# A change to a kernel

A Trainium2 kernel in raw Bass. Each change is traced through the code before it is run; then its result is given, and at the end why.

## The inputs

From the reference program:

~~~python
D_MODEL = 1024
BATCH = 1
SEQ = 256
DEPTH = 2
N_MIXERS = 2
N_RET_LAYERS = (DEPTH + 1) // 2
N_MLA_LAYERS = DEPTH // 2
DN_ALPHA = (2.0 * DEPTH) ** 0.25
DN_BETA = (8.0 * DEPTH) ** -0.25
LN_EPS = 1e-5
ROPE_BASE = 10000.0
RET_HEADS = 4
RET_DK = D_MODEL // RET_HEADS
RET_DV = 2 * RET_DK
RET_HK = RET_HEADS * RET_DK
RET_HV = RET_HEADS * RET_DV
RET_IN = 2 * RET_HK + 2 * RET_HV
RET_CHUNK = 128
MLA_HEADS = 8
MLA_NOPE = 128
MLA_ROPE = 64
MLA_VDIM = 128
MLA_Q_RANK = 384
MLA_KV_RANK = 256
MLA_IN = MLA_Q_RANK + MLA_KV_RANK + MLA_ROPE
MLA_QBLOCK = 128
PEER_HEADS = 8
PEER_NKEYS = 128
PEER_EXPERTS = PEER_NKEYS * PEER_NKEYS
PEER_DKEY = 256
PEER_HALF = PEER_DKEY // 2
PEER_TOPK = 16
PEER_TOKEN_BLOCK = 128
DEPTH_2 = 1
CHUNK = 64
QBLK = 128
MEM_LEN = 256
EPS = 1e-6
POOL_WIDTH = D_MODEL // 4
POOL_GROUPS = 4
POOL_GDIM = POOL_WIDTH // POOL_GROUPS
POOL_WINDOWS = (2, 4, 8, 16)
RWKV_WIDTH = D_MODEL // 4
RWKV_HEAD = 64
RWKV_HEADS = RWKV_WIDTH // RWKV_HEAD
def setup_inputs(seed=0):
    out = dict(first_inputs(seed))
    for name, value in second_inputs(seed + 1).items():
        if name != "x":
            out[name + "_2"] = value
    return out
def setup_inputs(seed=0):
    import zlib
    import numpy as np
    out = dict(_drawn_inputs(seed))
    spreads = {}
    factors = {'ret_gn_g': 8.0,
     'ret_gn_b': 7.889,
     'mla_q_norm': 8.0,
     'mla_kv_norm': 8.0,
     'mix_norm_g_2': 2.836,
     'pool_scale_2': 7.436,
     'rwkv_w2_2': 7.55,
     'rwkv_a0_2': 5.796,
     'rwkv_k_k_2': 6.921,
     'rwkv_k_a_2': 4.163,
     'rwkv_ln_w_2': 8.0,
     'rwkv_ln_b_2': 8.0,
     'diff_q_norm_2': 6.175,
     'diff_k_norm_2': 6.185,
     'diff_lk1_2': 4.37,
     'diff_lk2_2': 4.976,
     'diff_subln_2': 5.862,
     'xa_norm_g_2': 8.0,
     'mem_norm_g_2': 8.0,
     'xa_q_norm_2': 8.0,
     'xa_k_norm_2': 8.0,
     'ffn_norm_g_2': 12.47,
     'ffn_conv_b_2': 17.614}
    for name, (base, spread) in spreads.items():
        noise = np.random.default_rng([zlib.crc32(name.encode()), seed]).standard_normal(out[name].shape)
        drawn = base * np.exp(spread * noise) if base else spread * noise
        out[name] = __import__('jax').numpy.asarray(drawn.astype(out[name].dtype))
    for name, factor in factors.items():
        out[name] = (out[name] * factor).astype(out[name].dtype)
    return out
~~~

## The kernel

This version passes the check below. Parts that the changes do not touch are left out, as marked.

~~~python
from contextlib import ExitStack
import numpy as np
import concourse.bass as bass
from concourse import mybir
F32 = mybir.dt.float32
F32R = mybir.dt.float32r
I32 = mybir.dt.int32
U32 = mybir.dt.uint32
ALU = mybir.AluOpType
ACT = mybir.ActivationFunctionType
AX = mybir.AxisListType.X
P = 128
T = 256
TB = T // P
# ... lines 15 to 52 left out
PHASES = ("retention", "peer0", "mla", "peer1", "mixers", "cross", "ffn")
def rows(name, layer, k_tiles, c0, cols):
    return [(name, layer, k * P, P, ((c0, cols),)) for k in range(k_tiles)]
def weight_plan(phases):
    plan = []
    for phase in phases:
        if phase == "retention":
# ... lines 60 to 76 left out
        if phase == "mixers":
# ... lines 78 to 82 left out
        if phase == "cross":
            for n, w in enumerate(("xa_wk_2", "xa_wv_2", "xa_wq_2", "xa_wo_2")):
                plan.append((w, rows(w, 0, KD, 0, D)))
        if phase == "ffn":
# ... lines 87 to 92 left out
def constants():
# ... lines 94 to 109 left out
    for g, w in enumerate(POOL_WINDOWS):
# ... lines 111 to 114 left out
    before = np.concatenate([s < t, s <= t], 1).astype(np.float32)
# ... lines 116 to 139 left out
class Last:
    def __init__(self, step):
        self.step, self.counts, self.last = step, {}, None
    def next(self):
        return self.mark(self.step)
    def mark(self, sem, by=1):
        n = self.counts.setdefault(id(sem), Count())
        self.last = (sem, n.up(by))
        return sem, by
    def set(self, sem, n):
        self.counts[id(sem)] = Count(n)
        self.last = (sem, n)
# ... lines 152 to 155 left out
        self.of = {}
# ... lines 157 to 161 left out
class Memory:
    def __init__(self, base, start, size):
        self.base, self.at, self.end = base, start, start + size
    def take(self, *dims, parts=P):
        n = int(np.prod(dims))
        assert self.at + n <= self.end, ("SBUF", dims, self.at, self.end)
        v = self.base[0:parts, self.at:self.at + n]
        self.at += n
# ... lines 170 to 173 left out
def bcast(ap, axis, n):
    v = ap.unsqueeze(axis)
    return v.broadcast_to([*v.shape[:axis], n, *v.shape[axis + 1:]])
def build(nc, x, out, phases=PHASES):
    ctx = ExitStack()
    with ctx:
        def sem(name):
            return ctx.enter_context(nc.semaphore(name))
        ARENA = 32768
        LASTING = TB * D + 2 * P + RING * SLOT + 3072 + 3 * T + 640
        sb = ctx.enter_context(nc.sbuf_tensor("sb", [P, LASTING + ARENA], F32))
# ... lines 185 to 189 left out
        pair_at = lasting.at
        pair = lasting.take(3072)
        routes_at = lasting.at
        routes = lasting.take(3, T)
        stats = lasting.take(4, 2, 6)
        mv = lasting.take(2, 2)
        var8 = lasting.take(8, 2)
        rstd = lasting.take(16)
# ... lines 198 to 206 left out
        psum = ctx.enter_context(nc.psum_tensor("psum", [P, 8, BANK], F32))
        def ps(b0, n, parts=P):
            return psum[0:parts, b0:b0 + n, :].rearrange("p a b -> p (a b)")
        ring_loaded = [sem(f"ring_loaded{n}") for n in range(RING)]
        chunks_done = sem("chunks_done")
        psum_for_vec, psum_for_act = sem("psum_for_vec"), sem("psum_for_act")
        vec_served, act_served = sem("vec_served"), sem("act_served")
        vec_for_act, act_for_vec = sem("vec_for_act"), sem("act_for_vec")
        vec_for_pe, act_for_pe = sem("vec_for_pe"), sem("act_for_pe")
        vec_step, act_step = sem("vec_step"), sem("act_step")
        onehots_made, onehots_used = sem("onehots_made"), sem("onehots_used")
        gates_placed, routes_ready = sem("gates_placed"), sem("routes_ready")
# ... lines 219 to 225 stand in the diff
        begin, end, n_chunks = {}, {}, 0
        for key, chunks in plan:
            begin[key] = n_chunks
            n_chunks += len(chunks)
            end[key] = n_chunks
        chunk_size = {begin[key] + i: (k, sum(w for _, w in runs))
                      for key, chunks in plan for i, (_, _, _, k, runs) in enumerate(chunks)}
        hi_count, tile_count, split_count = {}, {}, {}
        for key, chunks in plan:
            if key not in WHOLE:
                mine = tile_count if key.startswith("peer") and key.endswith(("_u", "_v")) else hi_count
                for n in range(begin[key], end[key]):
                    split_count[n] = len(split_count) + 1
                    mine[n] = len(mine) + 1
        def whole(name):
# ... lines 241 to 256 stand in the diff
            if phase == "retention":
                a["qT"], a["kT"] = m.take(8, T), m.take(8, T)
                a["v"], a["g"] = m.take(TB, RET_HV), m.take(TB, RET_HV)
                a["y"] = m.take(TB, RET_HV)
                a["decay"] = m.take(4, TB * T)
                a["s"] = m.take(4, TB, T)
                a["tmp"] = m.take(2, 4, T)
                a["gn"] = m.take(2, RET_HV)
                a["ahead"] = m.take(2, TB * T)
                a["cos"], a["sin"] = m.take(T), m.take(T)
                a["posi"], a["ang"], a["turn"] = m.take(T), m.take(T), m.take(T)
                a["lg"] = m.take(8)
                a["freq"] = m.take(1)
                a["yT"] = a["v"].rearrange("p a b -> p (a b)").rearrange("p (k t) -> p k t", t=T)
                param(phase, a["posi"].bitcast(I32), everywhere(x["positions"][0]))
                param(phase, a["freq"], x["c_ret_freq"])
                param(phase, a["ahead"].rearrange("p a b -> p (a b)"), x["c_ahead"])
                param(phase, a["lg"], everywhere(whole("ret_log1m_decay")))
                param(phase, a["gn"][:, 0, :], everywhere(x["ret_gn_g"][0]))
                param(phase, a["gn"][:, 1, :], everywhere(x["ret_gn_b"][0]))
                norm_params(phase, m.take(2, D), "ln_mix_g", "ln_mix_b", 0)
            if phase.startswith("peer"):
# ... lines 279 to 282 left out
                late = Memory(sb, up.at, 8192)
# ... lines 284 to 293 left out
            if phase == "mla":
# ... lines 295 to 303 left out
                a["gain"] = m.take(Q_RANK + KV_RANK)
                param(phase, a["freq"], x["c_mla_freq"])
                param(phase, a["posi"].bitcast(I32), x["positions_cols"])
                param(phase, a["gain"][:, 0:Q_RANK], everywhere(x["mla_q_norm"][0]))
                param(phase, a["gain"][:, Q_RANK:], everywhere(x["mla_kv_norm"][0]))
                norm_params(phase, m.take(2, D), "ln_mix_g", "ln_mix_b", 1)
            if phase == "mixers":
# ... lines 311 to 316 left out
                late = Memory(sb, m.at, 2048)
                a["alibi"] = m.take(TB, 4, T)
                a["bt"], a["kt"] = late.take(*U, parts=C), late.take(*U, parts=C)
                late = Memory(sb, m.at, 2048)
# ... lines 321 to 324 left out
                a["sq"] = Memory(sb, m.at, D).take(2, 2 * T, parts=C)
# ... lines 326 to 335 left out
                late = Memory(sb, m.at, 2048)
                a["hn"] = m.take(TB, D)
                a["kk2"], a["kx"] = late.take(NH, T, parts=C), late.take(NH, T, parts=C)
                a["d"] = a["kk2"]
                late = Memory(sb, late.at - 2048, 2048)
                a["Tm"], a["TmT"] = late.take(*U, parts=C), late.take(*U, parts=C)
                late = Memory(sb, late.at - 2048, 2048)
                a["o"], a["osq"] = late.take(TB, 4, P), late.take(TB, 4, P)
                late = Memory(sb, m.at, 4112)
                a["z"] = m.take(16, T + 1, parts=C)
                a["lw"], a["L"], a["Pd"], a["Pp"] = (late.take(NH, T, parts=C) for _ in range(4))
                late = Memory(sb, late.at - 4096, 4096)
                a["tm"] = late.take(4, *U, parts=C)
                late, zm_at = Memory(sb, m.at, 4096), m.at
# ... lines 350 to 352 left out
                late = Memory(sb, late.at - 4096, 4096)
                a["rs"] = late.take(2, 8, T, parts=C)
                late = Memory(sb, m.at, 2048)
                a["ar"] = m.take(UN, 2, C, parts=C)
                a["pT"] = late.take(4, TB, T)
                late = Memory(sb, m.at, 4096)
# ... lines 359 to 362 left out
                late = Memory(sb, late.at - 3072, 3072)
# ... lines 364 to 367 left out
                param(phase, a["pool"].rearrange("p a b c -> p (a b c)"), x["c_pool"])
                param(phase, a["masks"], x["c_rwkv"])
                param(phase, a["pool_scale"], x["pool_scale_cols"])
                param(phase, a["pool_w"], x["pool_w_2"][0].rearrange("g c d -> c g d"))
                param(phase, a["w2"], x["rwkv_w2_2"][0])
                param(phase, a["a2"], x["rwkv_a2_2"][0])
                param(phase, a["g2"], x["rwkv_g2_2"][0].rearrange("(s p) c -> p s c", p=C))
                param(phase, a["ln"][:, 0, :], everywhere(x["rwkv_ln_w_2"][0], C))
                param(phase, a["ln"][:, 1, :], everywhere(x["rwkv_ln_b_2"][0], C))
                param(phase, a["channels"], x["channel_cols"])
                for i, name in enumerate(("diff_lq1_2", "diff_lk1_2", "diff_lq2_2", "diff_lk2_2")):
                    param(phase, a["lq"][:, i % 2, i // 2, :], everywhere(x[name][0]))
                param(phase, misc[:, 0:P], everywhere(x["diff_subln_2"][0]))
            if phase == "cross":
                a["mem"], a["mn"], a["hn"] = m.take(TB, D), m.take(TB, D), m.take(TB, D)
# ... lines 383 to 385 left out
                a["gain"] = m.take(2, XD)
                param(phase, a["mem"], x["mem_2"][0].rearrange("(b p) d -> p b d", p=P))
                a["norm"] = a["v"]
                param(phase, a["norm"][:, 0, :], everywhere(x["mem_norm_g_2"][0]))
                param(phase, a["norm"][:, 1, :], everywhere(x["xa_norm_g_2"][0]))
                param(phase, a["gain"][:, 0, :], everywhere(x["xa_k_norm_2"][0]))
                param(phase, a["gain"][:, 1, :], everywhere(x["xa_q_norm_2"][0]))
            if phase == "ffn":
                a["hn"], a["hid"] = m.take(TB, D), m.take(FF_TILES, T)
# ... lines 395 to 399 left out
                param(phase, a["taps_bias"], x["conv_cols"])
        gates_before, experts_before = {}, {}
        for n, phase in enumerate(p for p in phases if p.startswith("peer")):
# ... lines 403 to 407 left out
        def gp_less_j(gp, phase):
            base = gates_before[phase]
            gp.wait_ge(routes_ready, 1 + base // (2 * GROUPS))
            def group(t, upper, half):
                if upper or not isinstance(t, int):
                    gp.wait_ge(j_onehots, t + (base + upper * GROUPS - 1))
                gp.tensor_tensor(less_j[:, half], bcast(iota, 1, 4), bcast(routes[:, 1, bass.ds(t * 4, 4)], 2, P),
                                 ALU.subtract).then_inc(j_less, 1)
# ... lines 416 to 422 left out
        def _(sync):
# ... lines 424 to 430 left out
            def load(n, k, src):
# ... lines 432 to 436 left out
                dst = ring[0:k, n % RING, 0:cols]
                if len(src.shape) == 3:
                    dst = dst.rearrange("p (a b) -> p a b", a=src.shape[1])
                sync.dma_start(dst, src).then_inc(ring_loaded[n % RING], 16)
# ... lines 441 to 453 left out
                    load(n + r, P, src[r])
                with sync.Fori(1, NK // RING) as it:
                    for r in range(RING):
                        sync.wait_ge(chunk_split, it * RING + (split_count[n + r] - RING))
                        sync.dma_start(ring[:, (n + r) % RING, :], src[it * RING + r]).then_inc(ring_loaded[(n + r) % RING], 16)
                n += NK
            sync.wait_ge(phase_done, len(phases))
            for tb in range(TB):
                sync.dma_start(out[0, tb * P:(tb + 1) * P, :], h[:, tb, :]).then_inc(stored, 16)
            sync.wait_ge(stored, 16 * TB)
        @block.gpsimd
        def _(gp):
# ... lines 466 to 475 stand in the diff
            to_pe, act_to_pe = Count(), Count()
            def hold(bs):
                for who, served in banks.served.items():
                    owed = [banks.of[b][1] for b in bs if b in banks.of and banks.of[b][0] is served]
                    if owed:
                        pe.wait_ge(served, max(owed))
            def arrived(n):
                if n in split_count:
                    pe.wait_ge(chunk_split, split_count[n])
                else:
                    pe.wait_ge(ring_loaded[n % RING], 16 * (n // RING + 1))
            def parts(n):
                return ring_hi[:, n % SPLIT, :], ring_lo[:, n % SPLIT, :]
            def passes(o, a, b, first, last):
                for i, (p, q) in enumerate(((0, 0), (0, 1), (1, 0))):
# ... lines 491 to 493 left out
            def panel(key, lhs, form, b0, tiles, fed=None):
                kk = end[key] - begin[key]
                for k in range(kk):
                    if fed is not None and k >= fed and k % 4 == 0:
# ... lines 498 to 529 left out
            def stream_T(n, src=None):
                if src is not None:
                    pe.wait_ge(vec_for_pe, to_pe.up())
                elif n:
                    pe.wait_ge(phase_done, n)
                else:
                    pe.wait_ge(input_loaded, 64)
                src = h if src is None else src
# ... lines 538 to 544 left out
            def pe_retention(a):
                for n, who in enumerate("vvaaaa"):
# ... lines 547 to 586 left out
            def pe_peer(phase, a):
# ... lines 588 to 607 left out
                def hidden(n, split, i, buf, fresh=False):
# ... lines 609 to 612 left out
                    for k in range(KD):
                        for w, (p, q) in enumerate(((0, 0), (0, 1), (1, 0))):
# ... lines 615 to 652 left out
                def output(n, split, i, buf, first=False, last=False):
# ... lines 654 to 656 left out
                    for tb in range(TB):
                        for c in range(2):
                            for w, (p, q) in enumerate(((0, 0), (0, 1), (1, 0))):
# ... lines 660 to 766 left out
            def pe_mixers(a):
# ... lines 768 to 795 left out
                for w, (wt, slot) in enumerate((("w2", 12), ("a2", 13))):
# ... lines 797 to 826 left out
                for w, src in enumerate(("bt", "kt")):
# ... lines 828 to 897 left out
                for c in range(NC_):
# ... lines 899 to 902 left out
                    if c < NC_ - 1:
# ... lines 904 to 906 left out
                        for i, (lhs, rhs) in enumerate(terms):
# ... lines 908 to 953 left out
            def pe_cross(a):
                pe.wait_ge(vec_for_pe, to_pe.up())
                hold(range(4, 8))
                wait_all(transpose_in(lambda k, tb: a["mn"][:, tb, k * P:(k + 1) * P], KD, b0=4))
# ... lines 958 to 966 left out
                stream_T(0, a["hn"])
# ... lines 968 to 1005 left out
            for n, phase in enumerate(phases):
                if phase in ("mixers", "ffn"):
                    stream_T(n, A[phase]["hn"])
                elif phase != "cross":
                    stream_T(n)
                if phase == "retention":
                    pe_retention(A[phase])
                if phase == "mla":
                    pe_mla(A[phase])
                if phase == "mixers":
                    pe_mixers(A[phase])
                if phase == "cross":
                    pe_cross(A[phase])
                if phase == "ffn":
                    pe_ffn(A[phase])
                if phase.startswith("peer"):
                    pe_peer(phase, A[phase])
        @block.vector
        def _(vec):
            own = Last(vec_step)
            psum_v, from_act = Count(), Count()
            def done():
                vec.wait_ge(*own.last)
# ... lines 1029 to 1031 left out
            def lower(slot, part, count, k=P, wide=SLOT):
                vec.tensor_tensor(ring_lo[0:k, part, 0:wide], ring[0:k, slot, 0:wide], ring_hi[0:k, part, 0:wide].bitcast(F32),
                                  ALU.subtract).then_inc(chunk_split, 1)
# ... lines 1035 to 1053 left out
                split_to(end[key] + SPLIT)
                vec.wait_ge(chunks_done, end[key])
            def ln_stream(key, b0, phase):
                flat, norm = h.rearrange("p a b -> p (a b)"), A[phase]["norm"]
                panel_done(key)
                vec.scalar_tensor_tensor(flat, flat, ALPHA, ps(b0, 4), ALU.mult, ALU.add).then_inc(*own.mark(vec_served))
                done()
                for tb in range(TB):
                    for c in range(2):
                        vec.bn_stats(stats[:, 2 * tb + c, 0, :], h[:, tb, c * BANK:(c + 1) * BANK]).then_inc(*own.next())
                done()
                for tb in range(TB):
                    vec.bn_aggr(mv[:, tb, :], stats[:, 2 * tb:2 * tb + 2, 0, :]).then_inc(*own.next())
# ... lines 1067 to 1083 stand in the diff
                vec.tensor_copy(dst.rearrange("p a b -> p (a b)"), ps(b0, 2)).then_inc(*own.mark(vec_served))
            def take_split(hi, lo, b0, nb, wide=None):
                hi, lo = (v.rearrange("p a b -> p (a b)") for v in (hi, lo))
                src = ps(b0, nb)[:, 0:wide or nb * BANK]
                round_to(hi, src).then_inc(*own.next())
                done()
                vec.tensor_tensor(lo, src, hi.bitcast(F32), ALU.subtract).then_inc(*own.mark(vec_served))
                done()
            def feed(key, src, first=0):
                for k in range(first, end[key] - begin[key], 4):
                    if k >= KD:
                        split_to(begin[key] + k - 2)
# ... lines 1096 to 1100 left out
                    vec.tensor_tensor(lo, src[:, k:k + w, :], hi.bitcast(F32), ALU.subtract).then_inc(*own.mark(vec_for_pe))
                    done()
            def take_matrix(dst, b0=0):
                for i in range(2):
                    vec.wait_ge(psum_for_vec, psum_v.up())
                    take_split(dst[:, 0, 4 * i:4 * i + 4, :], dst[:, 1, 4 * i:4 * i + 4, :], b0 + 2 * i, 2)
            def reduced(dst, ang, turn, quarter):
# ... lines 1108 to 1113 left out
                vec.scalar_tensor_tensor(dst, turn, -TWO_PI_HI, ang, ALU.mult, ALU.add).then_inc(*own.next())
                done()
                vec.scalar_tensor_tensor(dst, turn, -TWO_PI_LO, dst, ALU.mult, ALU.add).then_inc(*own.next())
                done()
                if quarter:
                    vec.tensor_scalar(dst, dst, float(np.pi / 2), None, ALU.add).then_inc(*own.next())
                    done()
                vec.tensor_scalar(dst, dst, PI_IN, -PI_IN, ALU.min, ALU.max).then_inc(*own.next())
                done()
            def vec_retention(a, phase):
                split_to(2)
                vec.wait_ge(params_loaded, loads[phase])
# ... lines 1126 to 1142 left out
                cos, sin = bcast(a["cos"], 1, RET_HEADS), bcast(a["sin"], 1, RET_HEADS)
                for w, (dst, b0) in enumerate(((a["qT"], 4), (a["kT"], 0))):
                    panel_done(f"ret_in{w}")
                    src = ps(b0, 4).rearrange("p (h two t) -> p h two t", two=2, t=T)
                    to = dst.rearrange("p (h two) t -> p h two t", two=2)
# ... lines 1148 to 1152 left out
                    vec.tensor_tensor(to[:, :, 0, :], t1, t2, ALU.subtract).then_inc(*own.next())
# ... lines 1154 to 1163 left out
                for tb in range(TB):
# ... lines 1165 to 1171 left out
                    r = rstd[:, 4 * tb:4 * tb + 4]
# ... lines 1173 to 1176 left out
                    for hd in range(RET_HEADS):
                        vec.tensor_scalar(a["y"][:, tb, hd * BANK:(hd + 1) * BANK], ps(4 * tb + hd, 1),
                                          var8[:, 4 * tb + hd, 0:1], r[:, hd:hd + 1], ALU.subtract, ALU.mult).then_inc(*own.next())
                    done()
                    y = a["y"][:, tb, :]
                    vec.tensor_tensor(y, y, a["gn"][:, 0, :], ALU.mult).then_inc(*own.next())
                    done()
                    vec.tensor_tensor(y, y, a["gn"][:, 1, :], ALU.add).then_inc(*own.next())
                    done()
                    vec.tensor_tensor(y, y, a["g"][:, tb, :], ALU.mult).then_inc(*own.mark(vec_served))
                    done()
                for i in range(4):
                    from_psum()
                    if i < 2:
                        take_split(hT[:, 0, 4 * i:4 * i + 4, :], hT[:, 1, 4 * i:4 * i + 4, :], 2 * i, 2)
                    else:
                        vec.tensor_copy(a["yT"][:, 4 * i:4 * i + 4, :].rearrange("p a b -> p (a b)"), ps(2 * i, 2)).then_inc(*served())
# ... lines 1194 to 1200 stand in the diff
                done()
                for tb in range(TB):
                    vec.bn_aggr(mv[:, tb, :], stats[:, 2 * tb:2 * tb + 2, 0, :]).then_inc(*own.next())
                done()
                r = rstd[:, 0:TB]
# ... lines 1206 to 1217 stand in the diff
                flat = h.rearrange("p a b -> p (a b)")
                panel_done(key)
                vec.tensor_tensor(flat, flat, ps(b0, 4), ALU.add).then_inc(*own.mark(vec_served))
                done()
                vec.tensor_copy(misc[:, 511:512], iota[:, 0:1]).then_inc(*own.mark(phase_done))
                done()
            def softmax(src, p, top, total, last):
                rows_ = p.rearrange("p b h k -> p (b h) k")
                vec.tensor_reduce(top, src, AX, ALU.max).then_inc(*own.next())
                done()
                vec.tensor_tensor(rows_, src, bcast(top, 2, T), ALU.subtract).then_inc(*own.mark(vec_for_act))
                vec.wait_ge(act_for_vec, from_act.up())
# ... lines 1230 to 1233 left out
                vec.tensor_tensor(rows_, rows_, bcast(total, 2, T), ALU.mult).then_inc(*last())
# ... lines 1235 to 1245 left out
            def vec_mla(a, phase):
                half = ROPE // 2
                vec.wait_ge(params_loaded, loads[phase])
# ... lines 1249 to 1257 left out
                c, r = a["c"], rstd[:, 0:4]
# ... lines 1259 to 1271 left out
                for tb in range(TB):
                    for i, s in enumerate((slice(0, Q_RANK), slice(Q_RANK, Q_RANK + KV_RANK))):
                        vec.scalar_tensor_tensor(c[:, tb, s], c[:, tb, s], r[:, 2 * i + tb:2 * i + tb + 1], a["gain"][:, s],
                                                 ALU.mult, ALU.mult).then_inc(*own.next())
                def rotate(x1, x2, o1, o2, cos, sin, t):
# ... lines 1277 to 1281 left out
                    vec.tensor_tensor(o1, t[0], t[1], ALU.subtract).then_inc(*own.next())
# ... lines 1283 to 1290 left out
                for i in range(2):
# ... lines 1292 to 1295 left out
                    rotate(q[:, :, :, 0:half], q[:, :, :, half:], to[:, :, :, 0:half], to[:, :, :, half:],
                           bcast(a["cos"], 2, 4), bcast(a["sin"], 2, 4),
# ... lines 1298 to 1305 left out
                    softmax(ps(0, 4).rearrange("p (r k) -> p r k", k=T), a["p"], top8, sum8, served)
                    take_turned(a["pT"].rearrange("p h k t -> p (h k) t")[:, 0:4, :], 4)
                    from_psum()
                    take_split(hT[:, 0, 4 * i:4 * i + 4, :], hT[:, 1, 4 * i:4 * i + 4, :], 0, 2)
                ln_stream("mla_out", 4, phase)
            def vec_mixers(a):
                cols, zm = a["cols"], a["zm"]
                def col(i):
                    return bcast(cols[:, i, :], 2, T)
                def u3(v):
                    return v.rearrange("p h (c t) -> p (h c) t", c=NC_)
                def flat(v):
                    return v.rearrange("p a b -> p (a b)")
                vec.memset(a["z"][:, :, 0:1], 0.0).then_inc(*own.next())
                vec.memset(a["ones"], 1.0).then_inc(*own.next())
                vec.memset(a["pool_pairs"], 0.0).then_inc(*own.next())
                done()
                for i in range(2):
                    vec.tensor_copy(a["pool_pairs"].rearrange("p (g two) s c -> p g two s c", two=2)[:, :, i, i, :],
                                    a["pool_w"].rearrange("p (g two) c -> p g two c", two=2)[:, :, i, :]).then_inc(*own.next())
                split_to(end["slots1"] + SPLIT)
                vec.wait_ge(act_for_vec, from_act.up())
                done()
                vec.tensor_tensor(zm, a["z"][:, :, 0:T], a["z"][:, :, 1:T + 1], ALU.subtract).then_inc(*own.next())
                more(6, "slots3")
                done()
                vec.tensor_tensor(zm, zm, bcast(a["mu"], 2, T), ALU.mult).then_inc(*own.next())
                more(6, "slots3")
                done()
                vec.tensor_tensor(zm, zm, a["z"][:, :, 1:T + 1], ALU.add).then_inc(*own.mark(vec_for_act))
                split_to(end["pool_in"] + SPLIT)
                done()
# ... lines 1338 to 1340 left out
                vec.tensor_tensor(a["poolT"], ps(2, 1).rearrange("p (i t) -> p i t", t=T), bcast(a["pool_scale"], 2, T),
# ... lines 1342 to 1345 left out
                vec.tensor_tensor(hT[:, 1, 0:2, :], a["poolT"], hT[:, 0, 0:2, :].bitcast(F32), ALU.subtract).then_inc(*own.next())
# ... lines 1347 to 1354 left out
                vec.tensor_tensor(a["Pp"], a["L"], a["lw"], ALU.subtract).then_inc(*own.mark(vec_for_act))
# ... lines 1356 to 1388 left out
                for i, name in enumerate(("mab", "mak")):
                    from_psum()
                    vec.tensor_tensor(a[name], ps(4 * i, 4, C).rearrange("p (u t) -> p u t", u=UN),
                                      bcast(a["masks"][:, 0:2 * C], 1, UN), ALU.mult).then_inc(*served())
                done()
                idc = bcast(ident[0:C, 0:C], 1, UN)
                def units(b0):
                    return ps(b0, 2, C).rearrange("p (u c) -> p u c", u=UN)
                for b in range(LEVELS):
                    vec.tensor_tensor(a["aoff"], a["mab"][:, :, 0:C], bcast(a["masks"][:, (2 + b) * C:(3 + b) * C], 1, UN),
# ... lines 1399 to 1434 left out
                for c in range(NC_ - 1):
                    from_psum()
                    vec.tensor_tensor(a["S"][:, c], ps(2 + c, 1, C)[:, 0:NH * C].rearrange("p (h v) -> p h v", h=NH),
                                      bcast(pend[:, :, c], 2, C), ALU.mult).then_inc(*served())
                from_psum()
                y, ysq, mean, var = a["y"], a["ysq"], rstd[0:C, :], misc[0:C, 288:304]
# ... lines 1441 to 1444 left out
                vec.tensor_tensor(y, units(0), bcast(mean, 2, C), ALU.subtract).then_inc(*own.next())
# ... lines 1446 to 1451 left out
                vec.tensor_tensor(y, y, bcast(var, 2, C), ALU.mult).then_inc(*own.next())
# ... lines 1453 to 1455 left out
                for i, op in enumerate((ALU.mult, ALU.add)):
                    for hd in range(NH):
                        vec.tensor_tensor(y4[:, hd], y4[:, hd], bcast(a["ln"][:, i, hd * C:(hd + 1) * C], 1, NC_), op).then_inc(*own.next())
# ... lines 1459 to 1473 left out
                vec.tensor_tensor(lam[:, 2:3], lam[:, 1:2], lam[:, 0:1], ALU.subtract).then_inc(*own.next())
                done()
                vec.tensor_scalar(lam[:, 2:3], lam[:, 2:3], -LAMBDA_INIT, None, ALU.add).then_inc(*own.next())
                vec.wait_ge(alibi_loaded, 16)
# ... lines 1478 to 1491 left out
                vec.tensor_copy(o, ps(0, 2).rearrange("p (r v) -> p r v", v=P)).then_inc(*own.next())
                done()
                vec.tensor_tensor(osq, o, o, ALU.mult).then_inc(*own.next())
                done()
                vec.tensor_reduce(sum8, osq, AX, ALU.add).then_inc(*own.next())
                done()
                rooted(sum8, 1.0 / P, RMS_EPS)
                vec.tensor_tensor(o, o, bcast(sum8, 2, P), ALU.mult).then_inc(*own.next())
                done()
                vec.scalar_tensor_tensor(o, o, 1.0 - LAMBDA_INIT, bcast(misc[:, 0:P], 1, 8), ALU.mult, ALU.mult).then_inc(*served())
                from_psum()
                take_split(hT[:, 0, 4:8, :], hT[:, 1, 4:8, :], 2, 2)
# ... lines 1504 to 1511 stand in the diff
                    ahead = {"xa_wk_2": "xa_wv_2"}.get(key, key)
                    d8, s8 = (v.rearrange("p b (h e) -> p (b h) e", h=XH) for v in (dst, a["sq"]))
                    vec.tensor_copy(d8, ps(b0, 4).rearrange("p (r e) -> p r e", e=XD)).then_inc(*own.next())
                    more(1, ahead)
                    done()
                    vec.tensor_tensor(s8, d8, d8, ALU.mult).then_inc(*own.next())
                    more(1, ahead)
                    done()
                    vec.tensor_reduce(sum8, s8, AX, ALU.add).then_inc(*own.next())
                    done()
                    rooted(sum8, 1.0 / XD, RMS_EPS)
                    vec.tensor_tensor(d8, d8, bcast(sum8, 2, XD), ALU.mult).then_inc(*own.next())
                    more(1, ahead)
                    done()
                    vec.tensor_tensor(d8, d8, bcast(gain, 1, 8), ALU.mult).then_inc(*served())
                head_norm("xa_wk_2", 0, a["k"], a["gain"][:, 0, :])
                split_to(end["xa_wv_2"] + SPLIT)
                take_turned(a["kT"][:, 0:4, :], 0)
                take_matrix(hT)
                head_norm("xa_wq_2", 4, a["q"], a["gain"][:, 1, :])
                take_turned(a["qT"][:, 0:4, :], 0)
                from_psum()
                softmax(ps(4, 4).rearrange("p (r k) -> p r k", k=T), a["p"], top8, sum8, served)
                take_turned(a["pT"].rearrange("p h k t -> p (h k) t")[:, 0:4, :], 0)
                from_psum()
                take_split(hT[:, 0], hT[:, 1], 4, 4)
                add_stream("xa_wo_2", 0)
            def vec_ffn(a):
                for n in range(6):
                    b0, w = 4 * ((n + 1) % 2), min(4, FF_TILES - 4 * n)
                    panel_done(f"up{n}")
                    ahead = f"up{min(n + 1, 5)}"
                    v = ps(b0, 4).rearrange("p (i t) -> p i t", t=T)
                    c = a["conv"][:, n % 2]
                    for i in range(w):
                        f = 4 * n + i
                        vec.tensor_scalar(c[:, i, :], v[:, i, :], a["taps"][:, 2, f:f + 1], a["bias"][:, f:f + 1],
                                          ALU.mult, ALU.add).then_inc(*own.next())
                    done()
                    for tap in (1, 0):
                        back = 2 - tap
                        for i in range(w):
                            f = 4 * n + i
                            vec.scalar_tensor_tensor(c[:, i, back:], v[:, i, 0:T - back], a["taps"][:, tap, f:f + 1],
# ... lines 1556 to 1564 left out
            def vec_peer(a, phase):
# ... lines 1566 to 1598 left out
                for tb in range(TB):
# ... lines 1600 to 1606 left out
                    for hd in range(PH):
                        vec.tensor_tensor(c4[:, hd], bcast(v1[:, hd, 0, :], 2, TOPK), bcast(v1[:, hd, 1, :], 1, TOPK),
# ... lines 1609 to 1623 left out
                    for w in range(2):
                        for hd in range(PH):
                            vec.tensor_tensor(sel[:, hd], bcast(abf[:, w, hd, :], 2, TOPK), bcast(iota[:, 0:TOPK], 1, TOPK),
# ... lines 1627 to 1629 left out
                        for hd in range(PH):
                            vec.tensor_tensor(sel[:, hd], sel[:, hd], bcast(i1[:, hd, w, :], 1, TOPK), ALU.mult).then_inc(*own.next())
# ... lines 1632 to 1636 left out
                    vec.tensor_tensor(a["ijg"][:, 2, tb], top, top[:, :, 0:1].broadcast_to([P, PH, TOPK]), ALU.subtract).then_inc(
# ... lines 1638 to 1646 left out
                vec.tensor_tensor(gate, gate, bcast(den, 2, TOPK), ALU.mult).then_inc(*own.mark(vec_for_pe))
# ... lines 1648 to 1659 left out
                def place(t, upper, half):
# ... lines 1661 to 1671 left out
                with vec.Fori(0, HALF // RING - 1) as it:
                    for r in range(RING):
                        lower_tile(n + r, it * RING)
                        place(it * RING + r, 0, r % 2)
                        onehots(it * RING + (r + 2), 0, r % 2)
                for k in range(HALF - RING, HALF):
                    lower_tile(n + k)
                    place(k, 0, k % 2)
                    onehots((k + 2) % GROUPS, (k + 2) // GROUPS, k % 2)
                def weigh(tile, i, buf):
# ... lines 1682 to 1684 left out
                    vec.tensor_tensor(tile_w[:, buf, 1, :], w, tile_w[:, buf, 0, :].bitcast(F32), ALU.subtract).then_inc(weights_ready, 1)
# ... lines 1686 to 1689 left out
                for k in range(2):
                    place(k, 1, k)
# ... lines 1692 to 1697 left out
                with vec.Fori(0, HALF // RING - 1) as it:
                    for r in range(RING):
                        next_tile(it * RING + r, n + r, it * RING, r % 2)
                        place(it * RING + (r + 2), 1, r % 2)
                        onehots(it * RING + (r + 4), 1, r % 2)
                for k in range(HALF - RING, HALF - 2):
                    next_tile(k, n + k, 0, k % 2)
                    place(k + 2, 1, k % 2)
                vec.wait_ge(gates_placed, base + 2 * GROUPS)
                for k in range(HALF - 2, HALF):
                    next_tile(k, n + k, 0, k % 2)
                with vec.Fori(HALF // RING, NK // RING - 1) as it:
                    for r in range(RING):
                        next_tile(it * RING + r, n + r, it * RING, r % 2)
                for k in range(NK - RING, NK - 2):
                    next_tile(k, n + k, 0, k % 2)
                n_split.n = first_v + NK
                own.last = (chunk_split, split_count[first_v + NK - 1])
                ln_stream(phase + "_v", 0, phase)
# ... lines 1717 to 1723 stand in the diff
                    vec_retention(A[phase], phase)
                if phase == "mla":
                    vec_mla(A[phase], phase)
                if phase == "mixers":
                    vec_mixers(A[phase])
                if phase == "cross":
                    vec_cross(A[phase], phase)
                if phase == "ffn":
                    vec_ffn(A[phase])
                if phase.startswith("peer"):
                    vec_peer(A[phase], phase)
        @block.scalar
        def _(act):
            own = Last(act_step)
            psum_a, from_vec = Count(), Count()
            def done():
                act.wait_ge(*own.last)
            for dst, src in [(h[:, tb, :], x["x"][0, tb * P:(tb + 1) * P, :]) for tb in range(TB)] \
# ... lines 1742 to 1747 stand in the diff
                act.wait_ge(psum_for_act, psum_a.up())
                act.activation(dst.rearrange("p a b -> p (a b)"), ps(b0, nb), ACT.Copy).then_inc(*own.mark(act_served))
            def root(v):
                act.wait_ge(vec_for_act, from_vec.up())
                act.activation(v, v, ACT.Sqrt).then_inc(*own.mark(act_for_vec))
            def act_retention(a):
                lg = a["lg"]
                act.activation(lg, lg, ACT.Exp).then_inc(*own.next())
                done()
                act.activation(lg, lg, ACT.Ln, scale=-1.0, bias=1.0).then_inc(*own.mark(act_for_vec))
                act.wait_ge(vec_for_act, from_vec.up())
                act.activation(a["cos"], a["cos"], ACT.Sin).then_inc(*own.next())
# ... lines 1760 to 1763 left out
                for n in range(4):
                    b0 = 4 * ((n + 3) % 2)
                    act.wait_ge(chunks_done, end[f"ret_in{n + 2}"])
                    dst = (a["v"], a["g"])[n // 2][:, :, (n % 2) * 1024:(n % 2 + 1) * 1024]
                    for tb in range(TB):
                        i = act.activation(dst[:, tb, :], ps(b0 + 2 * tb, 2), ACT.Copy if n < 2 else ACT.Silu)
                        i.then_inc(*(own.mark(act_served) if tb else own.next()))
                root(rstd[:, 0:4])
                root(rstd[:, 4:8])
                root(rstd[:, 0:TB])
# ... lines 1774 to 1783 left out
            def act_mla(a):
# ... lines 1785 to 1787 left out
                root(rstd[:, 0:4])
                for key, dst in (("mla_uq", "qnT"), ("mla_ukv", "knT")):
                    for n in range(2):
                        act.wait_ge(chunks_done, end[f"{key}{n}"])
                        act.activation(a[dst][:, 4 * n:4 * n + 4, :].rearrange("p a b -> p (a b)"), ps(4 * (1 - n), 2),
# ... lines 1793 to 1798 left out
                root(rstd[:, 0:TB])
            def act_mixers(a):
                def flat(v):
                    return v.rearrange("p a b -> p (a b)")
                for n in range(4):
# ... lines 1804 to 1806 left out
                    dst = a["z"][:, 8 * n:8 * n + 8, 1:T + 1] if n < 2 else a["qk"][:, n - 2]
                    for side in range(2):
                        act.activation(dst.rearrange("p (s two) t -> p s two t", two=2)[:, :, side, :],
# ... lines 1810 to 1820 left out
                for w, dst in enumerate(("lw", "a")):
                    for hd in range(NH):
                        act.activation(a[dst][:, hd, :], ps(2 * w + hd // 2, 1, C)[:, (hd % 2) * T:(hd % 2 + 1) * T],
# ... lines 1824 to 1836 left out
                for b in range(4):
                    quarter = slice(4 * b * T, 4 * (b + 1) * T)
                    act.activation(flat(a["sq"]), qk[:, quarter], ACT.Square).then_inc(*own.mark(act_for_pe))
                    root(rs[:, quarter])
                for dst, b0 in (("AkV", 0), ("U0", 6), ("X", 4)):
                    act.wait_ge(psum_for_act, psum_a.up())
                    if dst == "AkV":
                        act.dma_start(a["alibi"].rearrange("p a b c -> p (a b c)"), x["c_alibi"]).then_inc(alibi_loaded, 16)
                    act.activation(flat(a[dst]), ps(b0, 2, C), ACT.Copy).then_inc(*own.mark(act_served))
                root(misc[0:C, 288:304])
# ... lines 1847 to 1850 left out
                root(sum8_)
            sum8_ = misc[:, 264:272]
            def act_cross(a):
                root(rstd[:, 0:TB])
                root(rstd[:, 0:TB])
                root(sum8_)
# ... lines 1857 to 1859 left out
                root(sum8_)
# ... lines 1861 to 1867 left out
            def act_peer(a, phase):
                first_u, d0 = begin[phase + "_u"], experts_before[phase]
                def round_tile(n, loaded, read):
                    act.wait_ge(ring_loaded[n % RING], loaded)
# ... lines 1872 to 1913 left out
                        j_group(it * RING + (GROUPS + 4 + r), r % 2)
                with act.Fori(HALF // RING - 1, NK // RING - 1) as it:
                    for r in range(RING):
                        n = first_v + r + SPLIT
                        round_tile(n, it * 16 + 16 * (n // RING + 1), it * RING + (n - 1))
                for n in range(first_v + NK - RING + SPLIT, first_v + NK):
                    round_now(n)
                act.wait_ge(weights_ready, d0 + NK)
                load_params(phase)
                root(rstd[:, 0:TB])
            for n, phase in enumerate(phases):
                if n:
# ... lines 1926 to 1935 stand in the diff
                    act_mla(A[phase])
                if phase == "mixers":
                    act_mixers(A[phase])
                if phase == "cross":
                    act_cross(A[phase])
                if phase == "ffn":
                    act_ffn(A[phase])
                if phase.startswith("peer"):
                    act_peer(A[phase], phase)
def kernel(**inputs):
    import numpy as _np
    import concourse.bacc as _bacc
# ... lines 1948 to 1960 left out
~~~

## The check

Each version is built for the chip and then run in the instruction-level simulator with its race detector on. The run must end, and the outputs must be finite and agree with the reference within bounds. A version can fail by a data race, a semaphore race, a deadlock, NaN or inf, wrong values, a read of memory that it has not written, or a refusal by the build. The simulator fills memory that was never written with NaN and refuses most reads of bytes that still belong to an earlier tile. The race detector takes semaphore waits and drains, with what follows from them, as order. Queue order serves between TensorE's matmuls and transposes, except in the row-tile case below; on another engine it does not order a compute instruction's write after an earlier compute instruction's read, whatever the distance. It also counts as data races, when nothing orders them, two engines on one PSUM bank and 32-partition quadrant, reads included; two matmuls from different row tiles of one tiling mode into one bank and quadrant; and two Pool instructions in which different Q7 cores both read or both write the same 16 partitions, the cores being counted from each operand's start partition. A wait on an engine's compute instruction covers its earlier compute instructions. Most reads of SBUF or PSUM bytes last written under another tensor's name are refused, padding included.

## Change 1, to the kernel above

~~~diff
--- before.py
+++ after.py
@@ -219,7 +219,7 @@
         j_less, j_apart, j_onehots = sem("j_less"), sem("j_apart"), sem("j_onehots")
         gelu_done, weights_hi, weights_ready = sem("gelu_done"), sem("weights_hi"), sem("weights_ready")
         chunk_hi, tile_hi, chunk_split = sem("chunk_hi"), sem("tile_hi"), sem("chunk_split")
-        alibi_loaded = sem("alibi_loaded")
+        alibi_loaded, norm_loaded = sem("alibi_loaded"), sem("norm_loaded")
         input_loaded, params_loaded, phase_done = sem("input_loaded"), sem("params_loaded"), sem("phase_done")
         stored = sem("stored")
         plan = weight_plan(phases)
@@ -241,16 +241,14 @@
             a = x[name]
             dims = "abcdef"[:len(a.shape)]
             return a.rearrange(f"{' '.join(dims)} -> ({' '.join(dims)})")
-        params, A = {}, {}
+        params, norms, A = {}, {}, {}
         def param(phase, dst, src):
             params.setdefault(phase, []).append((dst, src))
         def everywhere(ap, parts=P):
             return ap.partition_broadcast(parts)
         def norm_params(phase, place, g, b, l):
             A[phase]["norm"] = place
-            param(phase, place[:, 0, :], everywhere(x[g][l]))
-            if b is not None:
-                param(phase, place[:, 1, :], everywhere(x[b][l]))
+            norms[phase] = [(place[:, i, :], everywhere(x[name][l])) for i, name in enumerate((g, b)) if name]
         for phase in phases:
             m = arena()
             a = A[phase] = {}
@@ -466,10 +464,11 @@
             for phase in phases:
                 if phase.startswith("peer"):
                     gp_less_j(gp, phase)
-        loads, at = {}, 0
+        loads, norm_loads, at, norms_at = {}, {}, 0, 0
         for phase in phases:
             at += len(params.get(phase, []))
-            loads[phase] = 16 * at
+            norms_at += len(norms.get(phase, []))
+            loads[phase], norm_loads[phase] = 16 * at, 16 * norms_at
         @block.tensor
         def _(pe):
             banks = Banks({"v": vec_served, "a": act_served})
@@ -1067,17 +1066,16 @@
                 done()
                 vec.tensor_scalar(rstd[:, 0:TB], mv[:, :, 1], LN_EPS, None, ALU.add).then_inc(*own.mark(vec_for_act))
                 more(2, key)
+                vec.wait_ge(norm_loaded, norm_loads[phase])
+                for tb in range(TB):
+                    vec.scalar_tensor_tensor(h[:, tb, :], h[:, tb, :], mv[:, tb, 0:1], norm[:, 0, :],
+                                             ALU.subtract, ALU.mult).then_inc(*own.next())
                 vec.wait_ge(act_for_vec, from_act.up())
                 vec.reciprocal(rstd[:, 0:TB], rstd[:, 0:TB]).then_inc(*own.next())
                 done()
-                vec.wait_ge(params_loaded, loads[phase])
                 for tb in range(TB):
-                    vec.tensor_scalar(h[:, tb, :], h[:, tb, :], mv[:, tb, 0:1], rstd[:, tb:tb + 1],
-                                      ALU.subtract, ALU.mult).then_inc(*own.next())
-                done()
-                vec.tensor_tensor(h, h, bcast(norm[:, 0, :], 1, TB), ALU.mult).then_inc(*own.next())
-                done()
-                vec.tensor_tensor(h, h, bcast(norm[:, 1, :], 1, TB), ALU.add).then_inc(*own.mark(phase_done))
+                    vec.scalar_tensor_tensor(h[:, tb, :], h[:, tb, :], rstd[:, tb:tb + 1], norm[:, 1, :],
+                                             ALU.mult, ALU.add).then_inc(*(own.mark(phase_done) if tb else own.next()))
                 done()
             def take_turned(dst, b0):
                 vec.wait_ge(psum_for_vec, psum_v.up())
@@ -1194,7 +1192,7 @@
                 done()
                 feed("ret_out", a["yT"], KD)
                 ln_stream("ret_out", 0, phase)
-            def rms_stream(src, dst, gain, phase):
+            def rms_stream(src, dst, gain, loaded):
                 for tb in range(TB):
                     for c in range(2):
                         vec.bn_stats(stats[:, 2 * tb + c, 0, :], src[:, tb, c * BANK:(c + 1) * BANK]).then_inc(*own.next())
@@ -1206,12 +1204,14 @@
                 vec.tensor_tensor(r, mv[:, :, 0], mv[:, :, 0], ALU.mult).then_inc(*own.next())
                 done()
                 vec.scalar_tensor_tensor(r, r, RMS_EPS, mv[:, :, 1], ALU.add, ALU.add).then_inc(*own.mark(vec_for_act))
+                vec.wait_ge(*loaded)
+                for tb in range(TB):
+                    vec.tensor_tensor(dst[:, tb, :], src[:, tb, :], gain, ALU.mult).then_inc(*own.next())
                 vec.wait_ge(act_for_vec, from_act.up())
                 vec.reciprocal(r, r).then_inc(*own.next())
                 done()
-                vec.wait_ge(params_loaded, loads[phase])
                 for tb in range(TB):
-                    vec.scalar_tensor_tensor(dst[:, tb, :], src[:, tb, :], rstd[:, tb:tb + 1], gain, ALU.mult, ALU.mult).then_inc(
+                    vec.tensor_scalar(dst[:, tb, :], dst[:, tb, :], rstd[:, tb:tb + 1], None, ALU.mult).then_inc(
                         *(own.mark(vec_for_pe) if tb == TB - 1 else own.next()))
                 done()
             def add_stream(key, b0):
@@ -1504,8 +1504,8 @@
                 add_stream("mix_out", 4)
             def vec_cross(a, phase):
                 vec.wait_ge(params_loaded, loads[phase])
-                rms_stream(a["mem"], a["mn"], a["norm"][:, 0, :], phase)
-                rms_stream(h, a["hn"], a["norm"][:, 1, :], phase)
+                rms_stream(a["mem"], a["mn"], a["norm"][:, 0, :], (params_loaded, loads[phase]))
+                rms_stream(h, a["hn"], a["norm"][:, 1, :], (params_loaded, loads[phase]))
                 take_matrix(hT, 4)
                 def head_norm(key, b0, dst, gain):
                     panel_done(key)
@@ -1717,7 +1717,7 @@
             vec.wait_ge(input_loaded, 64)
             for n, phase in enumerate(phases):
                 if phase in ("mixers", "ffn"):
-                    rms_stream(h, A[phase]["hn"], A[phase]["norm"][:, 0, :], phase)
+                    rms_stream(h, A[phase]["hn"], A[phase]["norm"][:, 0, :], (norm_loaded, norm_loads[phase]))
                 if phase != "cross":
                     take_matrix(hT)
                 if phase == "retention":
@@ -1742,6 +1742,8 @@
                     + [(ident, x["c_ident"]), (iota, x["c_iota"])]:
                 act.dma_start(dst, src).then_inc(input_loaded, 16)
             def load_params(phase):
+                for dst, src in norms.get(phase, []):
+                    act.dma_start(dst, src).then_inc(norm_loaded, 16)
                 for dst, src in params.get(phase, []):
                     act.dma_start(dst, src).then_inc(params_loaded, 16)
             def copy_turned(dst, b0, nb=2):
@@ -1926,10 +1928,10 @@
                     act.wait_ge(phase_done, n)
                 if not phase.startswith("peer"):
                     load_params(phase)
-                    if phase in ("retention", "mixers", "cross", "ffn"):
+                    if phase in ("mixers", "ffn"):
+                        root(rstd[:, 0:TB])
+                    if phase in ("retention", "mixers"):
                         act.wait_ge(params_loaded, loads[phase])
-                if phase in ("mixers", "ffn"):
-                    root(rstd[:, 0:TB])
                 if phase == "retention":
                     act_retention(A[phase])
                 if phase == "mla":
~~~

### Trace

1. Diff, hunk by hunk.
- Semaphore: `norm_loaded` is added.
- `norm_params`: its transfers go into `norms[phase]` instead of `params[phase]`; `if name` drops a missing `b`.
- Totals: `loads` now counts only `params`; `norm_loads` is a cumulative 16 per norm transfer.
- `ln_stream`: waits `norm_loaded`, does `(h - mean) * g` in place, waits for ACT's root, reciprocal, then `h * rstd + b`. The `params_loaded` wait is removed.
- `rms_stream`: takes a `loaded` pair, multiplies by gain before the root returns, scales `dst` by `rstd` afterwards. Its `params_loaded` wait becomes `vec.wait_ge(*loaded)`.
- `vec_cross`: passes `(params_loaded, loads[phase])`.
- Vector phase loop: mixers and ffn pass `(norm_loaded, norm_loads[phase])`.
- `load_params`: norm transfers are issued first, onto `norm_loaded`.
- ACT phase loop: `root(rstd[:, 0:TB])` for mixers and ffn now stands before the `params_loaded` wait, which remains for retention and mixers only.

2. Does the `norm_loaded` count hold? In retention there are two norm transfers, `ln_mix_g` and `ln_mix_b`, so `norm_loads["retention"]` is 32. If peer0 also has two, its total is 64, and so on. Several transfers share the semaphore, and the Trainium skill's DMA page warns that increments of different transfers in flight can fill one another's count. Every wait here asks for the total of all transfers issued so far. The next phase's are issued only after `act.wait_ge(phase_done, n)`, and the Vector engine marks `phase_done` after its own norm wait. No intermediate count is used, so this one holds.

3. Can `ln_stream` deadlock by waiting on `norm_loaded` before `act_for_vec`? The Vector engine posts `vec_for_act` first. In `act_peer` the order is `act.wait_ge(weights_ready, d0 + NK)`, `load_params(phase)`, `root(rstd[:, 0:TB])`; the weights are finished before `ln_stream`. In other phases the loads go out at the phase start. No cycle appears.

4. Arithmetic and order in `ln_stream`. `mv` is complete, since `done()` precedes the `rstd` add. The two products (tb 0 and 1) write different halves of `h`. The `reciprocal` is marked on `vec_step` after them, and the following `done()` waits for it, which covers the earlier products. The second pass then gives `(h - mean) * g * rstd + b`, equal to the old formula up to rounding. The final instruction, tb = 1, marks `phase_done`, and that wait covers tb = 0. Operands are SBUF tensors with `[P, 1]` scalars, all from partition 0, so no quadrant mismatch arises.

5. `rms_stream`: `dst = src * gain`, then `reciprocal` plus `done()`, then `dst *= rstd`. The in-place pass follows a wait that covers the product. Only the last instruction posts `vec_for_pe`, after the tb = 0 scale, so PE sees finished data.

6. Which readers lived off the removed `params_loaded` wait? For retention, `vec_retention` opens with `vec.wait_ge(params_loaded, loads[phase])`. `vec_mla` and `vec_cross` have the same line. `vec_mixers(a)` and `vec_ffn(a)` take no phase, and each was covered by the wait inside `rms_stream`.

7. Mixers, Vector engine, after the change. The stream is: `bn_stats`, `bn_aggr`, the `rstd` sum posting `vec_for_act`; `norm_loaded` wait; two products; `act_for_vec` wait; reciprocal and two scales; `take_matrix(hT)`; then `vec_mixers`. There, after three memsets and `done()`, the first reader of a parameter is
`vec.tensor_copy(a["pool_pairs"]..., a["pool_w"]...)`.
`pool_w` is written by `param(phase, a["pool_w"], x["pool_w_2"]...)`, a transfer that increments `params_loaded`. The printed lines from the head of `vec_mixers` to this copy are continuous and have no wait on that semaphore.

8. Does ACT's root carry the order indirectly? ACT issues `load_params("mixers")`, then `root(rstd[:, 0:TB])`, and only then `act.wait_ge(params_loaded, loads[phase])`. The `act_for_vec` increment met by `rms_stream` therefore precedes ACT's own wait. It shows that the transfer was issued, not that its bytes landed. The next `act_for_vec` wait in `vec_mixers` stands after the `pool_w` copies.

9. Does `take_matrix` carry it? It waits `psum_for_vec` twice. PE's transposes come from `stream_T(n, A[phase]["hn"])`, which starts on `pe.wait_ge(vec_for_pe, ...)`, posted by the Vector engine itself. Bank reuse concerns earlier servings. ACT's first copies in mixers follow its `params_loaded` wait, but they need projections of `hT`, which is made later by this same `take_matrix`. Nothing on this path passes through the parameter wait.

10. Does `norm_loaded` order the later `pool_w` transfer, both being issued from ACT? The norm transfers go first, so their completion could say nothing about later ones; the DMA page further states that completion is not FIFO per issuing engine. So the write of `pool_w` and the Vector read of it have no order between them. The memory is one tensor, `sb`; being late in time would not by itself order the pair.

11. ffn. ACT's old wait list held `"ffn"`; it is gone, and `rms_stream` waits only for the norm. `vec_ffn` enters on `panel_done("up0")` and reads `a["taps"][:, 2, f:f + 1]` and `a["bias"]`; `taps_bias` is a `params_loaded` transfer. The printed beginning has no parameter wait. The `def` line of `panel_done` and the body of `split_to`, which it calls, are left out, though, so this second case is less firm than mixers.

12. Cross: ACT's wait is dropped, but `vec_cross` still waits first, and the first ACT work is a root posted by the Vector engine afterwards. That is ordered.

13. Weighing. The arithmetic, counts and slot order stand. The unordered pair on `pool_w` exists on every schedule, because no semaphore path joins the transfer's completion to the copy, and mixers runs before ffn. Even if the data has landed by then, the detector still has no ordering; stale bytes would be a further consequence. The forecast is a data race, met first at the `pool_w` copy in mixers.

Verdict before the run: it fails with a data race (chance of passing: 6 in 100).

### Result

The version failed with a data race.

~~~text
RaceCondition: Single-core race (core 0)
READ(sb) without proper synchronization with prior op WRITE(sb) that updates params_loaded to 224, but this READ only waited on params_loaded >= 160. The prior op is SDMA packets on HWDGE queue of Activation (qActDynamicHW) engines 0,1,2,3,4,5,6,7,8,9,10,11,12,13,14,15 (#26 on engine 0).
Prior Instruction I-14691 : ACT DMACopy out=[dt.float32@sb_set+22658:[[43648, 64], [64, 4], [1, 64]]] in=[dt.float32@in_pool_w_2_set:[[64, 64], [4096, 4], [1, 64]]] queue=qActDynamicHW mode=Copy oob_is_err=True cce_op=AluOpType.bypass single_packet=False ant_dge_precooked=False  update:S[params_loaded]+=16
Current Instruction I-12660 : DVE TensorCopy wait:S[vec_step]>=851 out=[dt.float32@sb_set+17026:[[43648, 64], [256, 2], [1, 64]]] in=[dt.float32@sb_set+22658:[[43648, 64], [128, 2], [1, 64]]]  update:S[vec_step]++1
~~~

## Trying a fix

Step 7 found it. 160 counts ten retention and mla transfers; 224 is the fourth mixers one, `pool_w`, which the DVE TensorCopy reads. The parameter wait belongs after `rms_stream`, before `take_matrix(hT)`: it restores order for later readers and also closes step 11's `ffn` case.

~~~diff
--- before.py
+++ after.py
@@ -1719,4 +1719,5 @@
                 if phase in ("mixers", "ffn"):
                     rms_stream(h, A[phase]["hn"], A[phase]["norm"][:, 0, :], (norm_loaded, norm_loads[phase]))
+                    vec.wait_ge(params_loaded, loads[phase])
                 if phase != "cross":
                     take_matrix(hT)
~~~

Both phases wait for their full cumulative parameter count before the `hT` split and every later Vector read. ACT has issued those transfers before its root, so no cycle arises. Later increments follow `phase_done`. The remaining risk is a PE or ACT parameter read not ordered behind `take_matrix(hT)`, or a left-out reader; projections likely need `hT` first, so passing is likely. Chance of passing: 88 in 100.

The patched version passed the check.

The run confirms that the new wait gives the parameter reads of `vec_mixers` their order; it was not run on a chip. The wait cures the fault with somewhat more order than the printed reads need: `take_matrix(hT)` and the three memsets now follow the parameter transfers too, while the early gain products keep their place. One line serves both phases, so the `ffn` half was not tested alone.

## Why change 1 failed

The deciding rule is on the Trainium skill's DMA page: landed data is known only by the full completion semaphore, so neither the issue of a transfer nor a signal that ACT posts before its own wait will do. Until the change, the `params_loaded` wait inside `rms_stream` protected the reads of `vec_mixers`, whose printed lines up to the `pool_w` copies have no parameter wait. ACT's root carried the same order, since it then came after ACT's own `params_loaded` wait; the change took away both paths.

A chip has no order here either, so it could read stale weights if the transfer were late. How likely that is was not run.

The trace in hindsight. The forecast was right. Steps 7 and 8 decided it and hold. The message settles that no left-out line orders the `pool_w` pair. Step 11's second fault, in ffn, rested on the unprinted body of `split_to`, which `panel_done` calls; the patched version puts the wait before `vec_ffn` as well, so it no longer has that gap. That ffn fails by itself was not run. Step 13's stale bytes were not shown either, since the message reports only missing order.

To carry over. When a wait inside a shared helper is moved to another semaphore, list every later read, on that engine or ordered behind it on another, that relied on the old wait, in each phase that calls the helper, and find the wait, direct or through another engine, that now covers it.
